# Two-layer trunk of gated feed-forward blocks and conv, recurrence and attention mixing

A Trainium2 kernel in Tile, and a series of changes to it. Each change is traced through the code, then its result is given.

The activations stay in SBUF feature-major in `xT`, and each of the two layers runs `ffn`, `mix` and `ffn` on them in Python-unrolled loops. `granule` loads weight rows by DMA and splits them into F32R high and low parts on ScalarE and VectorE. `mm3` then sums three TensorE products into PSUM banks tagged mm, sc, pt and po, which have 3, 2, 2 and 1 slots. `mix` computes a gated recurrence in chunks of 64 (`hgrn`), a causal attention with a decay term (`fox_attend`) and a three-tap convolution, then projects the results through `w_mix_out`. Semaphores follow from tracked reads and writes of tiles, a slot passes on when the last access of its earlier tile is done, and explicit edges in `table` and `act` keep activations behind their table load.

## The inputs

The reference program's inputs, by name, type and shape:

~~~text
x: float32 [1, 512, 1024]
ffn1_norm: float32 [2, 1024]
ffn1_w_in: float32 [2, 1024, 5632]
ffn1_w_out: float32 [2, 2816, 1024]
mix_norm: float32 [2, 1024]
w_mix_in: float32 [2, 1024, 3336]
conv_w: float32 [2, 3, 256]
hgrn_lb_logits: float32 [2, 256]
hgrn_out_gain: float32 [2, 64]
fox_q_gain: float32 [2, 64]
fox_k_gain: float32 [2, 64]
fox_f_bias: float32 [2, 8]
w_mix_out: float32 [2, 1024, 1024]
ffn2_norm: float32 [2, 1024]
ffn2_w_in: float32 [2, 1024, 5632]
ffn2_w_out: float32 [2, 2816, 1024]
~~~

## The kernel

This version passes the check below.

~~~python
from contextlib import ExitStack
import concourse.bass as bass
import concourse.tile as tile
from concourse import mybir
from concourse._compat import with_exitstack
from concourse.masks import make_identity
F32 = mybir.dt.float32
F32R = mybir.dt.float32r
BF16 = mybir.dt.bfloat16
U8 = mybir.dt.uint8
I32 = mybir.dt.int32
AF = mybir.ActivationFunctionType
ALU = mybir.AluOpType
AX = mybir.AxisListType
LNEXP = "natural_log_exp_and_others"
SILU = "silu_and_others"
NOSYNC = mybir.DependencyInfo(mybir.DependencyClass.NoSync, mybir.DependencyReason.DATA)
BANKS = {"mm": 3, "sc": 2, "pt": 2, "po": 1}
P = 128
T = 512
D = 1024
DEPTH = 2
KD = D // P
FF = 2816
NFF = FF // P
EPS = 1e-6
CH = 64
NCH = T // CH
HD = 64
NH = 8
C_X, C_B, C_C, H_Q, H_F, H_I, H_G = (256 * i for i in range(7))
F_Q, F_K, F_V, F_F = 1792, 2304, 2816, 3328
class Trunk:
    def __init__(self, ctx, tc):
        self.tc = tc
        self.nc = tc.nc
        nc = self.nc
        self.const = ctx.enter_context(tc.tile_pool(name="const", bufs=1))
        self.res = ctx.enter_context(tc.tile_pool(name="res", bufs=1))
        self.wp = ctx.enter_context(tc.tile_pool(name="wp", bufs=1))
        self.ps = ctx.enter_context(
            tc.tile_pool(name="ps", bufs=1, space=bass.MemoryType.PSUM)
        )
        self.ident = self.const.tile([P, P], F32, tag="ident", name="ident")
        make_identity(nc, self.ident)
        self.ones_mean = self.const.tile([P, P], F32, tag="ones_mean", name="ones_mean")
        nc.vector.memset(self.ones_mean, 1.0 / D)
        self.epsc = self.const.tile([P, 1], F32, tag="epsc", name="epsc")
        nc.vector.memset(self.epsc, EPS)
        self.xT = self.res.tile([P, KD, T], F32, tag="xT", name="xT")
        self.xh = [
            self.res.tile([P, T], F32R, tag=f"xh{k}", name=f"xh{k}") for k in range(KD)
        ]
        self.xl = [
            self.res.tile([P, T], F32R, tag=f"xl{k}", name=f"xl{k}") for k in range(KD)
        ]
        self.uid = 0
        self.ntog = 0
        self.tab, self.tab_users = None, []
        self.build_consts()
    def build_consts(self):
        nc = self.nc
        c = self.const
        self.ones_r = c.tile([1, P], F32, tag="ones_r", name="ones_r")
        nc.vector.memset(self.ones_r, 1.0)
        self.ones_blk = c.tile([P, P], F32, tag="ones_blk", name="ones_blk")
        nc.vector.memset(self.ones_blk, 0.0)
        for h in range(2):
            nc.vector.memset(self.ones_blk[64 * h : 64 * h + 64, 64 * h : 64 * h + 64], 1.0 / 64)
        self.smask = c.tile([P, T], F32, tag="smask", name="smask")
        nc.vector.memset(self.smask, 1.0)
        nc.vector.memset(self.smask.rearrange("p (c t) -> p c t", t=CH)[:, :, 0:1], 0.0)
        self.identb = c.tile([P, P], BF16, tag="identb", name="identb")
        nc.vector.tensor_copy(self.identb, self.ident)
        self.utri = c.tile([P, T], F32R, tag="utri", name="utri")
        self.maskb = c.tile([P, P], BF16, tag="maskb", name="maskb")
        self.lmask = c.tile([P, 6, P], U8, tag="lmask", name="lmask")
        with self.tc.tile_pool(name="ctmp", bufs=1) as tp:
            ft = tp.tile([P, P], I32, tag="ft", name="ft")
            pt = tp.tile([P, P], I32, tag="pt", name="pt")
            nc.gpsimd.iota(ft, pattern=[[1, P]], base=0, channel_multiplier=0)
            nc.gpsimd.iota(pt, pattern=[[0, P]], base=0, channel_multiplier=1)
            ftf = tp.tile([P, P], F32, tag="ftf", name="ftf")
            ptf = tp.tile([P, P], F32, tag="ptf", name="ptf")
            nc.vector.tensor_copy(ftf, ft)
            nc.vector.tensor_copy(ptf, pt)
            x = tp.tile([P, P], I32, tag="x", name="x")
            nc.vector.tensor_tensor(x, ft, pt, op=ALU.bitwise_xor)
            xf = tp.tile([P, P], F32, tag="xf", name="xf")
            nc.vector.tensor_copy(xf, x)
            later = tp.tile([P, P], F32, tag="later", name="later")
            nc.vector.tensor_tensor(later, ftf, ptf, op=ALU.is_gt)
            a = tp.tile([P, P], F32, tag="a", name="a")
            b = tp.tile([P, P], F32, tag="b", name="b")
            for l in range(1, 7):
                nc.vector.tensor_scalar(a, xf, scalar1=float(2 ** (l - 1)), scalar2=None, op0=ALU.is_ge)
                nc.vector.tensor_scalar(b, xf, scalar1=float(2**l), scalar2=None, op0=ALU.is_lt)
                nc.vector.tensor_mul(a, a, b)
                nc.vector.tensor_mul(self.lmask[:, l - 1, :], a, later)
            nc.vector.tensor_scalar(self.maskb, later, scalar1=-1e30, scalar2=None, op0=ALU.mult)
            nc.vector.tensor_tensor(self.utri[:, :P], ftf, ptf, op=ALU.is_ge)
            of = tp.tile([P, T - P], F32, tag="of", name="of")
            nc.vector.memset(of, 1.0)
            nc.vector.tensor_copy(self.utri[:, P:], of)
    def n(self, s):
        self.uid += 1
        return f"{s}_{self.uid}"
    def bank(self, tag):
        return self.ps.tile([P, T], F32, tag=tag, name=self.n(tag), bufs=BANKS[tag])
    def next4(self):
        self.ntog += 1
        return [self.bank(t) for t in (("mm", "mm", "mm", "po"), ("sc", "sc", "pt", "pt"))[self.ntog % 2]]
    def table(self, name):
        p = self.nc.scalar.preload_act_table_set(name)
        for user in self.tab_users:
            self.tc.add_manual_dep(p.ins, user, NOSYNC, reason="table order")
        self.tab_users = []
        self.tab = p.ins.name
    def act(self, out, in_, func, **kw):
        i = self.nc.scalar.activation(out, in_, func, **kw)
        if self.tab is not None:
            self.tc.add_manual_dep(i.ins, self.tab, NOSYNC, reason="table order")
        self.tab_users.append(i.ins.name)
    def granule(self, parts, kk):
        nc = self.nc
        st = self.wp.tile([P, 2, 520], F32, tag="st", name=self.n("st"), bufs=3)
        c = 0
        for ap in parts:
            w = ap.shape[1]
            nc.sync.dma_start(
                st[:, :kk, c : c + w], ap.rearrange("(k p) c -> p k c", p=P)
            )
            c += w
        res = []
        with self.tc.high_priority():
            step = kk if c * kk <= 528 else 1
            for j in range(0, kk, step):
                hi = self.wp.tile([P, 528], F32R, tag="hi", name=self.n("hi"), bufs=4)
                lo = self.wp.tile([P, 528], F32R, tag="lo", name=self.n("lo"), bufs=4)
                h3, l3 = (
                    a[:, : step * c].rearrange("p (k c) -> p k c", k=step) for a in (hi, lo)
                )
                nc.scalar.copy(h3, st[:, j : j + step, :c])
                nc.vector.tensor_sub(l3, st[:, j : j + step, :c], h3)
                res += [(h3[:, i, :], l3[:, i, :]) for i in range(step)]
        return res
    def mm3(self, acc, ah, al, bh, bl, first, last):
        nc = self.nc
        nc.tensor.matmul(acc, ah, bh, start=first, stop=False, skip_group_check=True)
        nc.tensor.matmul(acc, ah, bl, start=False, stop=False, skip_group_check=True)
        nc.tensor.matmul(acc, al, bh, start=False, stop=last, skip_group_check=True)
    def stream(self, jobs, parts_of, act, nk, mid=None):
        k = 0
        while k < nk:
            kk = min(2, nk - k)
            if mid is not None and k == 4:
                mid()
            rows = self.granule(parts_of(k, kk), kk)
            end = k + kk == nk
            order = (
                [(job, j) for job in jobs for j in range(kk)]
                if end
                else [(job, j) for j in range(kk) for job in jobs]
            )
            for (acc, cols, toks, *more), j in order:
                ah, al = act(k + j)
                hi, lo = rows[j]
                first, last = k + j == 0 and not more, end and j == kk - 1
                if toks is None:
                    self.mm3(acc, hi[:, cols], lo[:, cols], ah, al, first, last)
                else:
                    self.mm3(acc, ah[:, toks], al[:, toks], hi[:, cols], lo[:, cols], first, last)
            k += kk
    def xact(self, k):
        return self.xh[k], self.xl[k]
    def begin_norm(self, gain_ap):
        nc = self.nc
        self.gain = self.const.tile([P, KD], F32, tag="gain", name=self.n("gain"), bufs=2)
        nc.sync.dma_start(self.gain, gain_ap.rearrange("(k p) -> p k", p=P))
        self.sqacc = None
    def norm_part(self, j, pool):
        nc = self.nc
        xj = self.xT[:, j, :]
        nc.scalar.activation(self.xh[j], xj, AF.Copy, scale=self.gain[:, j : j + 1])
        nc.vector.scalar_tensor_tensor(
            out=self.xl[j], in0=xj, scalar=self.gain[:, j : j + 1], in1=self.xh[j],
            op0=ALU.mult, op1=ALU.subtract,
        )
        if j == 0:
            self.sqacc = self.res.tile([P, T], F32, tag="sqa", name=self.n("sqa"))
            nc.scalar.activation(self.sqacc, xj, AF.Square)
        else:
            sq = pool.tile([P, T], F32, tag="t", name=self.n("sq"), bufs=self.tb)
            nc.scalar.activation(sq, xj, AF.Square)
            nc.vector.tensor_add(self.sqacc, self.sqacc, sq)
    def rsqrt(self, out, v, r, t):
        nc = self.nc
        nc.scalar.activation(t, r, AF.Square)
        nc.vector.scalar_tensor_tensor(out=t, in0=v, scalar=EPS, in1=t, op0=ALU.add, op1=ALU.mult)
        nc.vector.tensor_scalar(t, t, scalar1=-0.5, scalar2=1.5, op0=ALU.mult, op1=ALU.add)
        nc.vector.tensor_mul(out, r, t)
    def end_norm(self, bank, pool):
        nc = self.nc
        nc.tensor.matmul(bank, self.ones_mean, self.sqacc, start=True, stop=True)
        r = pool.tile([P, T], F32, tag="t", name=self.n("nr"), bufs=self.tb)
        t = pool.tile([P, T], F32, tag="t", name=self.n("nt"), bufs=self.tb)
        self.table(LNEXP)
        self.act(r, bank, AF.Ln, bias=self.epsc)
        self.act(r, r, AF.Exp, scale=-0.5)
        self.inv = self.res.tile([P, T], F32, tag="inv", name=self.n("inv"))
        self.rsqrt(self.inv, bank, r, t)
    def ffn(self, w_in, w_out, next_gain):
        nc = self.nc
        tc = self.tc
        with tc.tile_pool(name=self.n("ffn"), bufs=1) as fp:
            self.tb = 3
            for half, (f0, nf) in enumerate(((0, 12), (12, NFF - 12))):
                gh, gl = {}, {}
                for f in range(f0, f0 + nf, 2):
                    banks = self.next4()
                    def parts(k, kk, f=f):
                        r = slice(k * P, (k + kk) * P)
                        return [
                            w_in[r, f * P : (f + 2) * P],
                            w_in[r, FF + f * P : FF + (f + 2) * P],
                        ]
                    self.stream(
                        [(bk, slice(c, c + P), None) for bk, c in zip(banks, (0, 256, 128, 384))],
                        parts, self.xact, KD,
                        (lambda: self.end_norm(self.bank("pt" if self.ntog % 2 == 0 else "mm"), fp))
                        if half == 0 and f == 0 else None,
                    )
                    if half == 0 and f == 0:
                        self.table(SILU)
                    for i in range(2):
                        pg, pu = banks[2 * i], banks[2 * i + 1]
                        gi = fp.tile([P, T], F32, tag="gi", name=self.n("gi"), bufs=2)
                        ui = fp.tile([P, T], F32, tag="ui", name=self.n("ui"), bufs=2)
                        nc.vector.tensor_mul(gi, pg, self.inv)
                        nc.vector.tensor_mul(ui, pu, self.inv)
                        self.act(gi, gi, AF.Silu)
                        nc.vector.tensor_mul(ui, gi, ui)
                        q = f + i - f0
                        gh[q] = fp.tile([P, T], F32R, tag=f"gh{q}", name=self.n("gh"))
                        gl[q] = fp.tile([P, T], F32R, tag=f"gl{q}", name=self.n("gl"))
                        nc.scalar.copy(gh[q], ui)
                        nc.vector.tensor_sub(gl[q], ui, gh[q])
                if half == 1 and next_gain is not None:
                    self.begin_norm(next_gain)
                for dg in range(2):
                    banks = self.next4()
                    def parts(k, kk, dg=dg):
                        r = slice((f0 + k) * P, (f0 + k + kk) * P)
                        return [w_out[r, dg * 512 : (dg + 1) * 512]]
                    self.stream(
                        [(bk, slice(c, c + P), None) for bk, c in zip(banks, (0, 128, 256, 384))],
                        parts, lambda k: (gh[k], gl[k]), nf,
                    )
                    for i in range(4):
                        j = dg * 4 + i
                        xj = self.xT[:, j, :]
                        nc.vector.scalar_tensor_tensor(
                            out=xj, in0=banks[i], scalar=0.5, in1=xj,
                            op0=ALU.mult, op1=ALU.add,
                        )
                        if half == 1 and next_gain is not None:
                            self.norm_part(j, fp)
    def lower_bounds(self, logits):
        nc = self.nc
        with self.tc.tile_pool(name="lbt", bufs=1) as tp:
            lg = tp.tile([P, DEPTH, 2], F32, tag="lg", name="lg")
            nc.sync.dma_start(lg, logits.rearrange("l (r p) -> p l r", p=P))
            m = tp.tile([P, 2], F32, tag="m", name="m")
            nc.vector.tensor_copy(m, lg[:, 0, :])
            for l in range(1, DEPTH):
                nc.vector.tensor_max(m, m, lg[:, l, :])
            e = tp.tile([P, DEPTH, 2], F32, tag="e", name="e")
            for l in range(DEPTH):
                nc.vector.tensor_sub(e[:, l, :], lg[:, l, :], m)
            self.act(e, e, AF.Exp)
            s = tp.tile([P, 2], F32, tag="s", name="s")
            nc.vector.tensor_copy(s, e[:, 0, :])
            for l in range(1, DEPTH):
                nc.vector.tensor_add(s, s, e[:, l, :])
            nc.vector.reciprocal(s, s)
            for l in range(DEPTH):
                nc.vector.tensor_mul(e[:, l, :], e[:, l, :], s)
            self.lb = self.const.tile([P, DEPTH, 2], F32, tag="lb", name="lb")
            self.lb1 = self.const.tile([P, DEPTH, 2], F32, tag="lb1", name="lb1")
            cum = tp.tile([P, 2], F32, tag="cum", name="cum")
            nc.vector.tensor_copy(cum, e[:, 0, :])
            for l in range(DEPTH):
                if l:
                    nc.vector.tensor_add(cum, cum, e[:, l, :])
                d = tp.tile([P, 2], F32, tag="d", name="d", bufs=2)
                nc.vector.tensor_sub(d, cum, e[:, 0, :])
                nc.vector.tensor_scalar(
                    self.lb[:, l, :], d, scalar1=0.0, scalar2=1.0, op0=ALU.max, op1=ALU.min
                )
                nc.vector.tensor_scalar(
                    self.lb1[:, l, :], self.lb[:, l, :], scalar1=-1.0, scalar2=1.0,
                    op0=ALU.mult, op1=ALU.add,
                )
    def mix(self, l, w, w_out, conv_w, out_gain, q_gain, k_gain, f_bias, next_gain):
        nc, tc = self.nc, self.tc
        FM2 = [slice(0, P), slice(P, 2 * P)]
        TOK = [slice(c, c + P) for c in (0, 128, 256, 384)]
        with tc.tile_pool(name=self.n("mix"), bufs=1) as mp:
            col = lambda name, n: mp.tile([P, n], F32, tag=name, name=self.n(name))
            pair = lambda p, tag, dt=F32: [
                p.tile([P, T], dt, tag=f"{tag}{i}", name=self.n(tag)) for i in range(2)
            ]
            self.yh = pair(mp, "cyh", F32R) + pair(mp, "hyh", F32R)
            self.yl = pair(mp, "cyl", F32R) + pair(mp, "hyl", F32R)
            og, qkg, fb, cw = col("og", 1), col("qkg", 1), col("fb", NH), col("cw", 6)
            as_col = lambda v: v.rearrange("(p o) -> p o", o=1)
            for h in range(2):
                nc.gpsimd.dma_start(og[64 * h : 64 * h + 64, :], as_col(out_gain))
            nc.gpsimd.dma_start(qkg[:64, :], as_col(q_gain))
            nc.gpsimd.dma_start(qkg[64:, :], as_col(k_gain))
            nc.vector.tensor_scalar(qkg[:64, :], qkg[:64, :], scalar1=HD**-0.5, scalar2=None, op0=ALU.mult)
            nc.gpsimd.dma_start(fb, f_bias.partition_broadcast(P))
            for i in range(3):
                nc.gpsimd.dma_start(
                    cw[:, 2 * i : 2 * i + 2], conv_w[i].rearrange("(c p) -> p c", p=P)
                )
            def cols(*spans):
                return lambda k, kk: [w[k * P : (k + kk) * P, a : a + n] for a, n in spans]
            def features(spans, banks, mid=None):
                bs = [self.bank(t) for t in banks]
                self.stream(
                    [(b, c, None) for b, c in zip(bs, FM2)], cols(*spans), self.xact, KD, mid
                )
                return bs
            def tokens(a):
                bs = [self.bank("mm") for _ in range(2)]
                jobs = []
                for i in range(4):
                    acc = bs[i // 2][:, 256 * (i % 2) : 256 * (i % 2) + 256]
                    jobs.append((acc, slice(0, 256), TOK[i]) + ((False,) if i % 2 else ()))
                self.stream(jobs, cols((a, 256)), self.xact, KD)
                return bs
            with tc.tile_pool(name=self.n("hg"), bufs=1) as hp:
                self.tb = 8
                bz = features([(H_F, 256)], ("mm", "mm"))
                bg = features([(H_G, 256)], ("mm", "po"), lambda: self.end_norm(self.bank("pt"), hp))
                inv = self.inv
                z, q, sg = pair(hp, "z"), pair(hp, "q"), pair(hp, "sg")
                for i in range(2):
                    nc.vector.tensor_mul(z[i], bz[i], inv)
                for i in range(2):
                    nc.vector.tensor_mul(sg[i], bg[i], inv)
                self.table(SILU)
                for i in range(2):
                    self.act(sg[i], sg[i], AF.Silu)
                self.table(LNEXP)
                ib = self.bank("pt")
                for i in range(4):
                    nc.tensor.matmul(
                        ib[:, i : i + 1], inv[0:1, TOK[i]], self.ones_r[0:1, 0:1],
                        start=True, stop=True,
                    )
                self.invc, self.inv2 = col("invc", 4), col("inv2", 4)
                nc.vector.tensor_copy(self.invc, ib[:, 0:4])
                nc.vector.scalar_tensor_tensor(
                    out=self.inv2, in0=self.invc, scalar=1.0 / HD, in1=self.invc,
                    op0=ALU.mult, op1=ALU.mult,
                )
                bq = features([(H_Q, 256)], ("mm", "mm"))
                for i in range(2):
                    nc.vector.tensor_mul(q[i], bq[i], inv)
                bv = [self.bank(t) for t in ("mm", "mm", "mm", "po")]
                self.stream(
                    [(bv[i][:, :264], slice(0, 264), TOK[i]) for i in range(4)],
                    cols((H_I, 256), (F_F, 8)), self.xact, KD,
                )
                v = hp.tile([P, 4, 256], F32, tag="v", name=self.n("v"))
                zf = mp.tile([P, 4, NH], F32, tag="zf", name=self.n("zf"))
                for i in range(4):
                    nc.scalar.activation(
                        v[:, i, :], bv[i][:, :256], AF.Copy, scale=self.invc[:, i : i + 1]
                    )
                    nc.vector.scalar_tensor_tensor(
                        out=zf[:, i, :], in0=bv[i][:, 256:264], scalar=self.invc[:, i : i + 1],
                        in1=fb, op0=ALU.mult, op1=ALU.add,
                    )
                run = [self.hgrn(l, pr, hp, z[pr], q[pr], v, sg[pr], og) for pr in range(2)]
                while run:
                    for g in list(run):
                        if next(g, "end") == "end":
                            run.remove(g)
                self.fox_decay(mp, zf)
                half = [self.fox_qkv(mp, hf, tokens, TOK) for hf in range(1)]
            with tc.tile_pool(name=self.n("at"), bufs=1) as ap_:
                self.tb = 3
                self.yh += pair(ap_, "fyh0", F32R) + pair(ap_, "fyh1", F32R)
                self.yl += pair(ap_, "fyl0", F32R) + pair(ap_, "fyl1", F32R)
                self.fox_attend(ap_, 0, half[0], qkg)
                half.append(self.fox_qkv(mp, 1, tokens, TOK))
                self.fox_attend(ap_, 1, half[1], qkg)
                inv2 = ap_.tile([P, T], F32, tag="t", name=self.n("iv2"), bufs=self.tb)
                nc.scalar.activation(inv2, inv, AF.Square)
                for i in range(2):
                    bx, bc = features([(C_X + i * P, P), (C_C + i * P, P)], ("mm", "mm"))
                    self.conv_in(ap_, i, bx, bc, inv2, cw)
                bb = features([(C_B, 256)], ("mm", "mm"))
                for i in range(2):
                    self.conv_out(ap_, i, bb[i])
                self.begin_norm(next_gain)
                self.ntog = 0
                for dg in range(4):
                    banks = [self.bank(t) for t in (("mm", "mm"), ("sc", "sc"), ("pt", "pt"), ("mm", "po"))[dg]]
                    self.stream(
                        [(bk, c, None) for bk, c in zip(banks, FM2)],
                        lambda k, kk, dg=dg: [
                            w_out[k * P : (k + kk) * P, dg * 256 : (dg + 1) * 256]
                        ],
                        lambda k: (self.yh[k], self.yl[k]), KD,
                    )
                    for i in range(2):
                        j = dg * 2 + i
                        nc.vector.tensor_add(self.xT[:, j, :], banks[i], self.xT[:, j, :])
                        self.norm_part(j, ap_)
    def conv_in(self, pool, i, px, pc, inv2, cw):
        nc = self.nc
        u = pool.tile([P, T], F32, tag="t", name=self.n("cu"), bufs=self.tb)
        y = pool.tile([P, T], F32, tag=f"cy{i}", name=self.n("cy"))
        nc.scalar.copy(y, px)
        nc.vector.tensor_mul(u, pc, inv2)
        nc.vector.tensor_mul(u, u, y)
        tap = lambda j: cw[:, 2 * j + i : 2 * j + i + 1]
        nc.scalar.activation(y, u, AF.Copy, scale=tap(2))
        nc.vector.scalar_tensor_tensor(
            out=y[:, 1:], in0=u[:, : T - 1], scalar=tap(1), in1=y[:, 1:], op0=ALU.mult, op1=ALU.add
        )
        nc.vector.scalar_tensor_tensor(
            out=y[:, 2:], in0=u[:, : T - 2], scalar=tap(0), in1=y[:, 2:], op0=ALU.mult, op1=ALU.add
        )
        self.cy = getattr(self, "cy", {})
        self.cy[i] = y
    def conv_out(self, pool, i, pb):
        nc = self.nc
        y = self.cy[i]
        u = pool.tile([P, T], F32, tag="t", name=self.n("cu"), bufs=self.tb)
        nc.vector.tensor_mul(u, pb, self.inv)
        nc.vector.tensor_mul(u, y, u)
        nc.scalar.copy(self.yh[i], u)
        nc.vector.tensor_sub(self.yl[i], u, self.yh[i])
    def hgrn(self, l, pr, hp, z, q, v, sg, og):
        nc = self.nc
        tmp = lambda: hp.tile([P, T], F32, tag="t", name=self.n("t"), bufs=self.tb)
        own = lambda tag, shape: hp.tile(shape, F32, tag=f"{tag}{pr}", name=self.n(tag))
        lb, lb1 = self.lb[:, l, pr : pr + 1], self.lb1[:, l, pr : pr + 1]
        h, t, n = tmp(), tmp(), tmp()
        nc.vector.tensor_scalar(h, z, scalar1=0.0, scalar2=0.5, op0=ALU.min, op1=ALU.mult)
        nc.vector.tensor_sub(t, h, z)
        self.act(h, h, AF.Exp)
        self.act(n, t, AF.Exp)
        lf, k, b = own("lf", [P, T]), own("k", [P, T]), own("b", [P, T])
        nc.vector.scalar_tensor_tensor(out=lf, in0=n, scalar=lb, in1=h, op0=ALU.mult, op1=ALU.add)
        nc.vector.tensor_add(n, n, h)
        self.act(lf, lf, AF.Ln)
        self.act(n, n, AF.Ln)
        nc.vector.tensor_sub(lf, lf, n)
        nc.vector.tensor_tensor_scan(b, self.smask, lf, 0.0, op0=ALU.mult, op1=ALU.add)
        nc.vector.tensor_sub(t, t, n)
        self.act(t, t, AF.Exp)
        nc.scalar.activation(k, t, AF.Copy, scale=lb1)
        yield
        b3 = b.rearrange("p (c t) -> p c t", t=CH)
        kd = tmp()
        nc.vector.tensor_sub(
            kd.rearrange("p (c t) -> p c t", t=CH),
            b3[:, :, CH - 1 : CH].to_broadcast([P, NCH, CH]), b3,
        )
        self.act(kd, kd, AF.Exp)
        nc.vector.tensor_mul(kd, kd, k)
        tb = self.bank("pt")
        for i in range(4):
            nc.tensor.transpose(tb[:, i * P : (i + 1) * P], kd[:, i * P : (i + 1) * P], self.ident)
        kt = tmp()
        nc.scalar.copy(kt, tb)
        dc = own("dc", [P, NCH])
        self.act(dc, b3[:, :, CH - 1], AF.Exp)
        nc.vector.memset(dc[:, 0:1], 0.0)
        qe = own("qe", [P, T])
        self.act(qe, b, AF.Exp)
        nc.vector.tensor_mul(qe, qe, q)
        yield
        U, dec, S = tmp(), tmp(), own("S", [P, HD, NCH])
        U3, dec3 = (a.rearrange("p (v c) -> p v c", c=NCH) for a in (U, dec))
        for par in range(2):
            ub = self.bank("pt")
            r = slice(CH * par, CH * par + CH)
            for hh in range(2):
                o = slice(64 * hh, 64 * hh + 64)
                for i in range(4):
                    nc.tensor.matmul(
                        ub[o, i * HD : (i + 1) * HD],
                        kt[r, i * P + 64 * hh : i * P + 64 * hh + 64],
                        v[r, i, pr * P + 64 * hh : pr * P + 64 * hh + 64], start=True, stop=True,
                    )
            nc.scalar.copy(
                U3[:, :, par::2], ub[:, :256].rearrange("p (i v) -> p v i", i=4)
            )
        nc.scalar.copy(dec3, dc.unsqueeze(1).to_broadcast([P, HD, NCH]))
        nc.vector.tensor_tensor_scan(
            S.rearrange("p v c -> p (v c)"), dec, U, 0.0, op0=ALU.mult, op1=ALU.add
        )
        yield
        A = own("A", [P, 2, 4, P])
        for lev in range(7):
            if lev == 0:
                eq, ek = q, k
            else:
                e = tmp()
                blk = lambda a: a.rearrange("p (n two w) -> p n two w", two=2, w=2 ** (lev - 1))
                if lev == 1:
                    nc.scalar.copy(blk(e)[:, :, 0, :], blk(k)[:, :, 0, :])
                    self.act(blk(e)[:, :, 1, :], blk(lf)[:, :, 1, :], AF.Exp)
                else:
                    nb, w = T >> lev, 2 ** (lev - 1)
                    b4 = b.rearrange("p (n s) -> p n s", s=2 * w)
                    nc.vector.tensor_sub(
                        e.rearrange("p (n s) -> p n s", s=2 * w), b4,
                        b4[:, :, w - 1 : w].to_broadcast([P, nb, 2 * w]),
                    )
                    self.act(blk(e)[:, :, 0, :], blk(e)[:, :, 0, :], AF.Exp, scale=-1.0)
                    self.act(blk(e)[:, :, 1, :], blk(e)[:, :, 1, :], AF.Exp)
                    nc.vector.tensor_mul(blk(e)[:, :, 0, :], blk(e)[:, :, 0, :], blk(k)[:, :, 0, :])
                nc.vector.tensor_mul(blk(e)[:, :, 1, :], blk(e)[:, :, 1, :], blk(q)[:, :, 1, :])
                eq = ek = e
            for hh in range(2):
                sb = self.bank("sc")
                r = slice(64 * hh, 64 * hh + 64)
                for i in range(4):
                    c = slice(i * P, (i + 1) * P)
                    nc.tensor.matmul(sb[:, c], ek[r, c], eq[r, c], start=True, stop=True)
                s3 = sb.rearrange("p (i t) -> p i t", i=4)
                if lev == 0:
                    nc.vector.tensor_mul(
                        A[:, hh], s3, self.ident.unsqueeze(1).to_broadcast([P, 4, P])
                    )
                else:
                    nc.vector.copy_predicated(
                        A[:, hh], self.lmask[:, lev - 1 : lev, :].to_broadcast([P, 4, P]), s3
                    )
            yield
        ob = self.bank("po")
        for i in range(4):
            for hh in range(2):
                o = slice(64 * hh, 64 * hh + 64)
                nc.tensor.matmul(
                    ob[o, i * P : (i + 1) * P],
                    v[:, i, pr * P + 64 * hh : pr * P + 64 * hh + 64],
                    A[:, hh, i, :], start=True, stop=False, skip_group_check=True,
                )
                for c in (2 * i, 2 * i + 1):
                    if c:
                        nc.tensor.matmul(
                            ob[o, c * CH : (c + 1) * CH], S[o, :, c - 1],
                            qe[o, c * CH : (c + 1) * CH],
                            start=False, stop=c % 2 == 1, skip_group_check=True,
                        )
        o, sq, r, t = tmp(), tmp(), tmp(), tmp()
        nc.scalar.activation(sq, ob, AF.Square)
        nc.scalar.copy(o, ob)
        mb = self.bank("pt")
        nc.tensor.matmul(mb, self.ones_blk, sq, start=True, stop=True)
        self.act(r, mb, AF.Ln, bias=self.epsc)
        self.act(r, r, AF.Exp, scale=-0.5)
        self.rsqrt(r, mb, r, t)
        nc.vector.tensor_mul(o, o, r)
        nc.vector.scalar_tensor_tensor(out=o, in0=o, scalar=og, in1=sg, op0=ALU.mult, op1=ALU.mult)
        nc.scalar.copy(self.yh[2 + pr], o)
        nc.vector.tensor_sub(self.yl[2 + pr], o, self.yh[2 + pr])
    def fox_decay(self, mp, zf):
        nc = self.nc
        a = mp.tile([P, 4, NH], F32, tag="fa", name=self.n("fa"))
        lf = mp.tile([P, 4, NH], F32, tag="fl", name=self.n("fl"))
        nc.vector.scalar_tensor_tensor(out=a, in0=zf, scalar=-1.0, in1=zf, op0=ALU.mult, op1=ALU.min)
        self.act(a, a, AF.Exp)
        self.act(a, a, AF.Ln, bias=1.0)
        nc.vector.scalar_tensor_tensor(out=lf, in0=zf, scalar=0.0, in1=a, op0=ALU.min, op1=ALU.subtract)
        lh = mp.tile([P, 4, NH], F32R, tag="flh", name=self.n("flh"))
        ll = mp.tile([P, 4, NH], F32R, tag="fll", name=self.n("fll"))
        nc.scalar.copy(lh, lf)
        nc.vector.tensor_sub(ll, lf, lh)
        cb = self.bank("pt")
        for j in range(4):
            for part in (lh, ll):
                nc.tensor.matmul(
                    cb[:NH, j * P :], part[:, j, :], self.utri[:, : T - j * P],
                    start=j == 0 and part is lh, stop=j == 3 and part is ll,
                )
        self.negc = mp.tile([NH, 2, T], F32R, tag="negc", name=self.n("negc"))
        nc.scalar.activation(self.negc[:, 0, :], cb[:NH, :], AF.Copy, scale=-1.0)
        nc.vector.scalar_tensor_tensor(
            out=self.negc[:, 1, :], in0=cb[:NH, :], scalar=-1.0, in1=self.negc[:, 0, :],
            op0=ALU.mult, op1=ALU.subtract,
        )
    def fox_qkv(self, mp, hf, tokens, TOK):
        nc = self.nc
        qk = mp.tile([P, 4, 4, 2, HD], F32, tag="qk", name=self.n("qk"), bufs=2)
        for w, a in enumerate((F_Q, F_K)):
            for bi, bank in enumerate(tokens(a + 256 * hf)):
                src = bank.rearrange("p (i h d) -> p i h d", i=2, h=4)
                s8 = lambda tag: mp.tile([P, 2, 4], F32, tag=tag, name=self.n(tag), bufs=2)
                out = qk[:, 2 * bi : 2 * bi + 2, :, w, :]
                m, r, t = s8("fm"), s8("fr"), s8("ft")
                nc.scalar.activation(out, src, AF.Square)
                nc.vector.reduce_sum(m, out, axis=AX.X)
                bc = lambda c: c[:, 2 * bi : 2 * bi + 2].unsqueeze(2).to_broadcast([P, 2, 4])
                nc.vector.tensor_mul(m, m, bc(self.inv2))
                self.act(r, m, AF.Ln, bias=self.epsc)
                self.act(r, r, AF.Exp, scale=-0.5)
                self.rsqrt(r, m, r, t)
                nc.vector.tensor_mul(r, r, bc(self.invc))
                nc.vector.tensor_mul(out, src, r.unsqueeze(3).to_broadcast([P, 2, 4, HD]))
        V = mp.tile([P, 4, 4, 2, HD], F32R, tag="V", name=self.n("V"), bufs=2)
        for bi, bank in enumerate(tokens(F_V + 256 * hf)):
            for i in (2 * bi, 2 * bi + 1):
                src = bank[:, 256 * (i % 2) : 256 * (i % 2) + 256].rearrange("p (h d) -> p h d", d=HD)
                sc = self.invc[:, i : i + 1]
                nc.scalar.activation(V[:, i, :, 0, :], src, AF.Copy, scale=sc)
                nc.vector.scalar_tensor_tensor(
                    out=V[:, i, :, 1, :], in0=src, scalar=sc, in1=V[:, i, :, 0, :],
                    op0=ALU.mult, op1=ALU.subtract,
                )
        return qk, V
    def fox_prep(self, pool, h, qk, g):
        nc = self.nc
        tl = lambda p, tag: pool.tile([p, T], F32R, tag=tag, name=self.n(tag), bufs=2)
        QA, QB, KA, KB = tl(P, "QA"), tl(66, "QB"), tl(P, "KA"), tl(66, "KB")
        nc.gpsimd.dma_start(KB[64:66, :], self.negc[h : h + 1, :, :])
        nc.scalar.copy(QB[64:66, :], self.smask[64:66, 1:2].to_broadcast([2, T]))
        b = self.bank("pt")
        for i in range(4):
            nc.tensor.transpose(
                b[:, i * P : (i + 1) * P], qk[:, i, h % 4].rearrange("p w d -> p (w d)"), self.ident
            )
        nc.scalar.activation(QA[:64, :], b[:64, :], AF.Copy, scale=g[:64, :])
        nc.scalar.activation(KA[64:, :], b[64:, :], AF.Copy, scale=g[64:, :])
        nc.gpsimd.dma_start(QB[:64, :], QA[:64, :])
        nc.gpsimd.dma_start(KA[:64, :], KA[64:, :])
        nc.vector.scalar_tensor_tensor(
            out=QA[64:, :], in0=b[:64, :], scalar=g[:64, :], in1=QA[:64, :],
            op0=ALU.mult, op1=ALU.subtract,
        )
        nc.vector.scalar_tensor_tensor(
            out=KB[:64, :], in0=b[64:, :], scalar=g[64:, :], in1=KA[64:, :],
            op0=ALU.mult, op1=ALU.subtract,
        )
        return QA, QB, KA, KB
    def fox_attend(self, pool, hf, qkv, g):
        nc = self.nc
        qk, V = qkv
        tl = lambda tag, n: pool.tile([P, T], F32, tag=tag, name=self.n(tag), bufs=n)
        def scores(ops, i):
            QA, QB, KA, KB = ops
            c, n = slice(i * P, (i + 1) * P), (i + 1) * P
            sb = self.bank("sc")
            nc.tensor.matmul(sb[:, :n], QA[:, c], KA[:, :n], start=True, stop=False)
            nc.tensor.matmul(sb[:, :n], QB[:, c], KB[:, :n], start=False, stop=False)
            nc.tensor.matmul(sb[:, c], self.identb, self.maskb, start=False, stop=True)
            s1 = lambda tag: pool.tile([P, 1], F32, tag=tag, name=self.n(tag), bufs=3)
            nm, rs = s1("nm"), s1("rs")
            nc.vector.tensor_reduce(nm, sb[:, :n], axis=AX.X, op=ALU.max, negate=True)
            pb = tl("P", 3)
            self.act(pb[:, :n], sb[:, :n], AF.Exp, bias=nm, accum_out=rs)
            nc.vector.reciprocal(rs, rs)
            nc.vector.tensor_scalar(pb[:, :n], pb[:, :n], scalar1=rs, scalar2=None, op0=ALU.mult)
            return pb
        heads = range(4 * hf, 4 * hf + 4)
        items = [(h, i) for h in heads for i in range(4)]
        ops = {heads[0]: self.fox_prep(pool, heads[0], qk, g)}
        pb = {items[0]: scores(ops[heads[0]], 0)}
        for n, (h, i) in enumerate(items):
            if i == 1 and h + 1 in heads:
                ops[h + 1] = self.fox_prep(pool, h + 1, qk, g)
            if n + 1 < len(items):
                h2, i2 = items[n + 1]
                pb[h2, i2] = scores(ops[h2], i2)
            if i % 2 == 0:
                PH, PL = (
                    pool.tile([P, 4, 2, P], F32R, tag=t_, name=self.n(t_), bufs=2)
                    for t_ in ("PH", "PL")
                )
            if i == 0:
                ob = self.bank("po")
            tb = self.bank("pt")
            p = pb.pop((h, i))
            for j in range(i + 1):
                nc.tensor.transpose(tb[:, j * P : (j + 1) * P], p[:, j * P : (j + 1) * P], self.ident)
            t3 = tb.rearrange("p (j t) -> p j t", j=4)[:, : i + 1, :]
            nc.scalar.copy(PH[:, : i + 1, i % 2, :], t3)
            nc.vector.tensor_sub(PL[:, : i + 1, i % 2, :], t3, PH[:, : i + 1, i % 2, :])
            if i % 2 == 0:
                continue
            t0 = (i - 1) * P
            for j in range(i + 1):
                u = 1 if j == i else 0
                for part in (PH, PL):
                    nc.tensor.matmul(
                        ob[:, t0 + u * P : t0 + 2 * P],
                        V[:, j, h % 4].rearrange("p a d -> p (a d)"),
                        part[:, j, u:, :].rearrange("p i t -> p (i t)"),
                        start=j == 0 and part is PH, stop=j == i and part is PL,
                    )
            if i < 3:
                continue
            r = slice(64 * (h % 2), 64 * (h % 2) + 64)
            if h % 2 == 0:
                fo = tl("fo", 1)
            ft = tl("t", self.tb)
            nc.scalar.copy(ft[r, :], ob[64:, :])
            nc.vector.tensor_add(fo[r, :], ob[:64, :], ft[r, :])
            if h % 2:
                kt = 4 + h // 2
                nc.scalar.copy(self.yh[kt], fo)
                nc.vector.tensor_sub(self.yl[kt], fo, self.yh[kt])
    def load_x(self, x, gain):
        nc = self.nc
        with self.tc.tile_pool(name="xin", bufs=1) as xp:
            self.tb = 2
            xs = [xp.tile([P, D], F32, tag=f"xs{i}", name=f"xs{i}") for i in range(4)]
            for i in range(4):
                (nc.sync, nc.scalar)[i % 2].dma_start(xs[i], x[0, i * P : (i + 1) * P, :])
            self.begin_norm(gain)
            for j in range(KD):
                b = self.bank("mm" if j % 2 else "sc")
                for i in range(4):
                    nc.tensor.transpose(
                        b[:, i * P : (i + 1) * P], xs[i][:, j * P : (j + 1) * P], self.ident
                    )
                nc.scalar.copy(self.xT[:, j, :], b)
                self.norm_part(j, xp)
    def store_x(self, out):
        nc = self.nc
        with self.tc.tile_pool(name="xout", bufs=1) as xp:
            for i in range(4):
                for h in range(2):
                    b = self.bank("mm")
                    for q in range(4):
                        nc.tensor.transpose(
                            b[:, q * P : (q + 1) * P],
                            self.xT[:, h * 4 + q, i * P : (i + 1) * P], self.ident,
                        )
                    o = xp.tile([P, 512], F32, tag="o", name=self.n("o"), bufs=4)
                    if h:
                        nc.vector.tensor_copy(o, b)
                    else:
                        nc.scalar.copy(o, b)
                    nc.sync.dma_start(
                        out[0, i * P : (i + 1) * P, h * 512 : (h + 1) * 512], o
                    )
@with_exitstack
def trunk_kernel(
    ctx, tc, x, ffn1_norm, ffn1_w_in, ffn1_w_out, mix_norm, w_mix_in, conv_w,
    hgrn_lb_logits, hgrn_out_gain, fox_q_gain, fox_k_gain, fox_f_bias, w_mix_out,
    ffn2_norm, ffn2_w_in, ffn2_w_out, out,
):
    k = Trunk(ctx, tc)
    k.load_x(x, ffn1_norm[0])
    k.lower_bounds(hgrn_lb_logits)
    for l in range(DEPTH):
        k.ffn(ffn1_w_in[l], ffn1_w_out[l], mix_norm[l])
        k.mix(
            l, w_mix_in[l], w_mix_out[l], conv_w[l], hgrn_out_gain[l], fox_q_gain[l],
            fox_k_gain[l], fox_f_bias[l], ffn2_norm[l],
        )
        k.ffn(ffn2_w_in[l], ffn2_w_out[l], ffn1_norm[l + 1] if l + 1 < DEPTH else None)
    k.store_x(out)
_INS = [
    "x", "ffn1_norm", "ffn1_w_in", "ffn1_w_out", "mix_norm", "w_mix_in", "conv_w",
    "hgrn_lb_logits", "hgrn_out_gain", "fox_q_gain", "fox_k_gain", "fox_f_bias",
    "w_mix_out", "ffn2_norm", "ffn2_w_in", "ffn2_w_out",
]
def kernel(**inputs):
    import numpy as np
    import concourse.bacc as bacc
    from concourse.bass_utils import run_bass_kernel_spmd
    nc = bacc.Bacc("TRN2", target_bir_lowering=False, num_devices=1)
    arrays, args = {}, []
    for name in _INS:
        a = np.ascontiguousarray(inputs[name])
        arrays[f"in_{name}_dram"] = a
        args.append(
            nc.dram_tensor(
                f"in_{name}_dram", a.shape, mybir.dt.from_np(a.dtype), kind="ExternalInput"
            ).ap()
        )
    out = nc.dram_tensor("out_0_dram", (1, T, D), F32, kind="ExternalOutput").ap()
    with tile.TileContext(nc) as tc:
        trunk_kernel(tc, *args, out)
    r = run_bass_kernel_spmd(nc, [arrays], core_ids=[0])
    return r.results[0]["out_0_dram"]
~~~

## The check

Each version is built for the chip and then run in the instruction-level simulator with its race detector on. The run must end, and the outputs must be finite and agree with the reference within bounds. A version can fail by a data race (a PSUM bank conflict among them), a semaphore race, a deadlock, NaN or inf, wrong values, a read of memory that it has not written, or a refusal by the build. The simulator fills memory that was never written with NaN and refuses most reads of bytes that still belong to an earlier tile. Tile gives a tile its slot at its first write; tiles of one tag take their slots in the order in which the code first writes them, while other ready work may be reordered; a deadlock over slots is found when the kernel is built.

## Change 1, to the kernel above

~~~diff
--- before.py
+++ after.py
@@ -723,18 +723,24 @@
         nc = self.nc
         with self.tc.tile_pool(name="xin", bufs=1) as xp:
             self.tb = 2
-            xs = [xp.tile([P, D], F32, tag=f"xs{i}", name=f"xs{i}") for i in range(4)]
-            for i in range(4):
-                (nc.sync, nc.scalar)[i % 2].dma_start(xs[i], x[0, i * P : (i + 1) * P, :])
+            xs = []
+            for c in range(4):
+                t = xp.tile([P, 4, 256], F32, tag=f"xs{c}", name=f"xs{c}")
+                (nc.sync, nc.scalar)[c % 2].dma_start(
+                    t, x[0, :, c * 256 : (c + 1) * 256].rearrange("(i p) d -> p i d", p=P)
+                )
+                xs.append(t)
             self.begin_norm(gain)
             for j in range(KD):
-                b = self.bank("mm" if j % 2 else "sc")
+                b = self.bank(("mm", "sc", "pt")[j % 3])
                 for i in range(4):
                     nc.tensor.transpose(
-                        b[:, i * P : (i + 1) * P], xs[i][:, j * P : (j + 1) * P], self.ident
+                        b[:, i * P : (i + 1) * P],
+                        xs[j // 2][:, i, (j % 2) * P : (j % 2) * P + P], self.ident,
                     )
                 nc.scalar.copy(self.xT[:, j, :], b)
                 self.norm_part(j, xp)
+            self.build_consts()
     def store_x(self, out):
         nc = self.nc
         with self.tc.tile_pool(name="xout", bufs=1) as xp:
~~~

The change loads x as four column chunks instead of four row blocks, rotates the transposes over the mm, sc and pt banks, and adds a build_consts call at the end of load_x. Two things are to be checked: whether each xs slice holds the token and feature block its transpose needs, and whether every const tile of that call can take its single slot with no reader left on an earlier tile.

Chunk `c` puts x[0, 128i + p, 256c + d] at `t[p, i, d]`, because the source is rearranged by `"(i p) d -> p i d"` with p = 128 and i = 4. The transpose for `j` reads chunk `j // 2` at column `(j % 2) * P`, which is feature 256(j // 2) + 128(j % 2) = 128j, for tokens 128i onward. For j = 5 that is chunk 2, features 640 to 767. Each slice therefore holds its block. The eight `b` tiles use mm three times, sc three times and pt twice. Only j = 7 finds its slots used, and it needs one sc tile drained by its own `nc.scalar.copy(self.xT[:, j, :], b)`.

`const` has `bufs=1`, and `__init__` has already filled `ones_r`, `ones_blk`, `smask`, `identb`, `utri`, `maskb` and `lmask`. Between the two calls, `load_x` and `norm_part` touch `ident`, `gain`, `xh`, `xl` and `sqacc`, none of them in that list. Each earlier tile thus has only writes inside the first `build_consts`, and its slot waits for those alone. The second call rebinds every `self` name, so `mix` reads the new tiles.

Verdict: it passes the check.

Result: the version passed the check.

## Change 2, on top of change 1

~~~diff
--- before.py
+++ after.py
@@ -57,7 +57,6 @@
         self.uid = 0
         self.ntog = 0
         self.tab, self.tab_users = None, []
-        self.build_consts()
     def build_consts(self):
         nc = self.nc
         c = self.const
@@ -301,6 +300,15 @@
                     self.lb1[:, l, :], self.lb[:, l, :], scalar1=-1.0, scalar2=1.0,
                     op0=ALU.mult, op1=ALU.add,
                 )
+            one = tp.tile([P, DEPTH, 2], F32, tag="one", name="one")
+            nc.vector.tensor_scalar(
+                one, self.lb1, scalar1=0.0, scalar2=-1e30, op0=ALU.is_equal, op1=ALU.mult
+            )
+            nc.vector.tensor_scalar(
+                self.lb1, self.lb1, scalar1=2.0**-40, scalar2=None, op0=ALU.max
+            )
+            self.act(self.lb1, self.lb1, AF.Ln)
+            nc.vector.tensor_add(self.lb1, self.lb1, one)
     def mix(self, l, w, w_out, conv_w, out_gain, q_gain, k_gain, f_bias, next_gain):
         nc, tc = self.nc, self.tc
         FM2 = [slice(0, P), slice(P, 2 * P)]
@@ -464,17 +472,20 @@
         nc.vector.tensor_sub(lf, lf, n)
         nc.vector.tensor_tensor_scan(b, self.smask, lf, 0.0, op0=ALU.mult, op1=ALU.add)
         nc.vector.tensor_sub(t, t, n)
-        self.act(t, t, AF.Exp)
-        nc.scalar.activation(k, t, AF.Copy, scale=lb1)
+        self.act(k, t, AF.Exp, bias=lb1)
+        kb = own("kb", [P, T])
+        nc.vector.scalar_tensor_tensor(
+            out=kb, in0=t, scalar=lb1, in1=b, op0=ALU.add, op1=ALU.subtract
+        )
         yield
         b3 = b.rearrange("p (c t) -> p c t", t=CH)
         kd = tmp()
-        nc.vector.tensor_sub(
+        nc.vector.tensor_add(
             kd.rearrange("p (c t) -> p c t", t=CH),
-            b3[:, :, CH - 1 : CH].to_broadcast([P, NCH, CH]), b3,
+            b3[:, :, CH - 1 : CH].to_broadcast([P, NCH, CH]),
+            kb.rearrange("p (c t) -> p c t", t=CH),
         )
         self.act(kd, kd, AF.Exp)
-        nc.vector.tensor_mul(kd, kd, k)
         tb = self.bank("pt")
         for i in range(4):
             nc.tensor.transpose(tb[:, i * P : (i + 1) * P], kd[:, i * P : (i + 1) * P], self.ident)
@@ -510,40 +521,49 @@
         yield
         A = own("A", [P, 2, 4, P])
         for lev in range(7):
+            w = 2**lev // 2
+            half = lambda a, i: a.rearrange("p (n two w) -> p n two w", two=2, w=w)[:, :, i, :]
             if lev == 0:
                 eq, ek = q, k
             else:
                 e = tmp()
-                blk = lambda a: a.rearrange("p (n two w) -> p n two w", two=2, w=2 ** (lev - 1))
+                ref = b.rearrange("p (n s) -> p n s", s=2 * w)[:, :, w - 1 : w].to_broadcast(
+                    [P, T // (2 * w), w]
+                )
                 if lev == 1:
-                    nc.scalar.copy(blk(e)[:, :, 0, :], blk(k)[:, :, 0, :])
-                    self.act(blk(e)[:, :, 1, :], blk(lf)[:, :, 1, :], AF.Exp)
+                    nc.scalar.copy(half(e, 0), half(k, 0))
+                    self.act(half(e, 1), half(lf, 1), AF.Exp)
                 else:
-                    nb, w = T >> lev, 2 ** (lev - 1)
-                    b4 = b.rearrange("p (n s) -> p n s", s=2 * w)
-                    nc.vector.tensor_sub(
-                        e.rearrange("p (n s) -> p n s", s=2 * w), b4,
-                        b4[:, :, w - 1 : w].to_broadcast([P, nb, 2 * w]),
-                    )
-                    self.act(blk(e)[:, :, 0, :], blk(e)[:, :, 0, :], AF.Exp, scale=-1.0)
-                    self.act(blk(e)[:, :, 1, :], blk(e)[:, :, 1, :], AF.Exp)
-                    nc.vector.tensor_mul(blk(e)[:, :, 0, :], blk(e)[:, :, 0, :], blk(k)[:, :, 0, :])
-                nc.vector.tensor_mul(blk(e)[:, :, 1, :], blk(e)[:, :, 1, :], blk(q)[:, :, 1, :])
+                    nc.vector.tensor_add(half(e, 0), half(kb, 0), ref)
+                    nc.vector.tensor_sub(half(e, 1), half(b, 1), ref)
+                    self.act(e, e, AF.Exp)
+                nc.vector.tensor_mul(half(e, 1), half(e, 1), half(q, 1))
                 eq = ek = e
             for hh in range(2):
                 sb = self.bank("sc")
                 r = slice(64 * hh, 64 * hh + 64)
                 for i in range(4):
                     c = slice(i * P, (i + 1) * P)
-                    nc.tensor.matmul(sb[:, c], ek[r, c], eq[r, c], start=True, stop=True)
-                s3 = sb.rearrange("p (i t) -> p i t", i=4)
+                    if lev == 0:
+                        nc.tensor.matmul(sb[:, c], ek[r, c], eq[r, c], start=True, stop=True)
+                    else:
+                        nc.tensor.matmul(
+                            sb[:, i * 64 : (i + 1) * 64], ek[r, c], half(eq[r, c], 1),
+                            start=True, stop=True,
+                        )
                 if lev == 0:
                     nc.vector.tensor_mul(
-                        A[:, hh], s3, self.ident.unsqueeze(1).to_broadcast([P, 4, P])
+                        A[:, hh], sb.rearrange("p (i t) -> p i t", i=4),
+                        self.ident.unsqueeze(1).to_broadcast([P, 4, P]),
                     )
                 else:
+                    g = 64 // w
                     nc.vector.copy_predicated(
-                        A[:, hh], self.lmask[:, lev - 1 : lev, :].to_broadcast([P, 4, P]), s3
+                        half(A[:, hh].rearrange("p i t -> p (i t)"), 1).rearrange(
+                            "p (i n) w -> p i n w", i=4
+                        ),
+                        half(self.lmask[:, lev - 1, :], 1).unsqueeze(1).to_broadcast([P, 4, g, w]),
+                        sb[:, :256].rearrange("p (i n w) -> p i n w", i=4, w=w),
                     )
             yield
         ob = self.bank("po")
@@ -632,8 +652,8 @@
         nc = self.nc
         tl = lambda p, tag: pool.tile([p, T], F32R, tag=tag, name=self.n(tag), bufs=2)
         QA, QB, KA, KB = tl(P, "QA"), tl(66, "QB"), tl(P, "KA"), tl(66, "KB")
-        nc.gpsimd.dma_start(KB[64:66, :], self.negc[h : h + 1, :, :])
-        nc.scalar.copy(QB[64:66, :], self.smask[64:66, 1:2].to_broadcast([2, T]))
+        nc.sync.dma_start(KB[64:66, :].bitcast(F32), self.negc[h : h + 1, :, :].bitcast(F32))
+        nc.gpsimd.memset(QB[64:66, :], 1.0)
         b = self.bank("pt")
         for i in range(4):
             nc.tensor.transpose(
@@ -641,8 +661,8 @@
             )
         nc.scalar.activation(QA[:64, :], b[:64, :], AF.Copy, scale=g[:64, :])
         nc.scalar.activation(KA[64:, :], b[64:, :], AF.Copy, scale=g[64:, :])
-        nc.gpsimd.dma_start(QB[:64, :], QA[:64, :])
-        nc.gpsimd.dma_start(KA[:64, :], KA[64:, :])
+        nc.sync.dma_start(QB[:64, :].bitcast(F32), QA[:64, :].bitcast(F32))
+        nc.sync.dma_start(KA[:64, :].bitcast(F32), KA[64:, :].bitcast(F32))
         nc.vector.scalar_tensor_tensor(
             out=QA[64:, :], in0=b[:64, :], scalar=g[:64, :], in1=QA[:64, :],
             op0=ALU.mult, op1=ALU.subtract,
~~~

The change calls build_consts only in load_x, folds lb1 into hgrn's exponents through kb, computes only later-half score columns at levels 1 to 6, and moves fox_prep's DMAs to sync through F32 views. Two things are to be checked: whether the compacted sb columns match the halves of A and lmask in copy_predicated, and whether KA, QB and KB, filled in part through F32 views, are valid F32R matmul operands.

For `lev` from 1 to 6, `half(eq[r, c], 1)` has 64/w groups of w columns, so block `i` fills 64 columns of `sb` at `i * 64`, and four blocks fill 256. `sb[:, :256]` is read as (i, n, w) with n = 64/w. The later half of the flattened `A[:, hh]` has 256/w groups, split by `i=4` into 64/w, and the `lmask` half has `g = 64 // w`. At lev 6, w = 32 and g = 2. `lmask` is set only where the token is later than the key and bit lev − 1 is their highest difference, so the token lies in half 1. The columns match.

`QA, QB, KA, KB` are F32R tiles. The three sync DMAs view both sides as F32 and are plain copies. `nc.gpsimd.memset(QB[64:66, :], 1.0)` has no view, so its output is F32R. MEMSET deposits a constant's bits and has no float32r output; the other F32R writers here are converting instructions, such as `nc.vector.tensor_copy(self.utri[:, P:], of)`. The first `fox_prep`, for head 0 of layer 0, reaches this line, and the build cannot emit it.

Verdict: the build refuses it.

Result: the version was refused by the build.

~~~text
AssertionError: memset: ap has dtype dt.float32r, which MEMSET cannot write (the compiler back end fails NEFF generation with NCC_IXCG864, an ISA check); memset a float32 bitcast of the access pattern instead, ap.bitcast(dt.float32), which fills it with the constant's float32 bits (a float32r matmul truncates the low 12 mantissa bits of whatever the tile holds)
  line 794, in trunk_kernel: k.mix(
  line 406, in mix: self.fox_attend(ap_, 0, half[0], qkg)
  line 696, in fox_attend: ops = {heads[0]: self.fox_prep(pool, heads[0], qk, g)}
  line 656, in fox_prep: nc.gpsimd.memset(QB[64:66, :], 1.0)
~~~

## Change 3, on top of change 1

~~~diff
--- before.py
+++ after.py
@@ -57,7 +57,6 @@
         self.uid = 0
         self.ntog = 0
         self.tab, self.tab_users = None, []
-        self.build_consts()
     def build_consts(self):
         nc = self.nc
         c = self.const
@@ -301,6 +300,15 @@
                     self.lb1[:, l, :], self.lb[:, l, :], scalar1=-1.0, scalar2=1.0,
                     op0=ALU.mult, op1=ALU.add,
                 )
+            one = tp.tile([P, DEPTH, 2], F32, tag="one", name="one")
+            nc.vector.tensor_scalar(
+                one, self.lb1, scalar1=0.0, scalar2=-1e30, op0=ALU.is_equal, op1=ALU.mult
+            )
+            nc.vector.tensor_scalar(
+                self.lb1, self.lb1, scalar1=2.0**-40, scalar2=None, op0=ALU.max
+            )
+            self.act(self.lb1, self.lb1, AF.Ln)
+            nc.vector.tensor_add(self.lb1, self.lb1, one)
     def mix(self, l, w, w_out, conv_w, out_gain, q_gain, k_gain, f_bias, next_gain):
         nc, tc = self.nc, self.tc
         FM2 = [slice(0, P), slice(P, 2 * P)]
@@ -464,17 +472,20 @@
         nc.vector.tensor_sub(lf, lf, n)
         nc.vector.tensor_tensor_scan(b, self.smask, lf, 0.0, op0=ALU.mult, op1=ALU.add)
         nc.vector.tensor_sub(t, t, n)
-        self.act(t, t, AF.Exp)
-        nc.scalar.activation(k, t, AF.Copy, scale=lb1)
+        self.act(k, t, AF.Exp, bias=lb1)
+        kb = own("kb", [P, T])
+        nc.vector.scalar_tensor_tensor(
+            out=kb, in0=t, scalar=lb1, in1=b, op0=ALU.add, op1=ALU.subtract
+        )
         yield
         b3 = b.rearrange("p (c t) -> p c t", t=CH)
         kd = tmp()
-        nc.vector.tensor_sub(
+        nc.vector.tensor_add(
             kd.rearrange("p (c t) -> p c t", t=CH),
-            b3[:, :, CH - 1 : CH].to_broadcast([P, NCH, CH]), b3,
+            b3[:, :, CH - 1 : CH].to_broadcast([P, NCH, CH]),
+            kb.rearrange("p (c t) -> p c t", t=CH),
         )
         self.act(kd, kd, AF.Exp)
-        nc.vector.tensor_mul(kd, kd, k)
         tb = self.bank("pt")
         for i in range(4):
             nc.tensor.transpose(tb[:, i * P : (i + 1) * P], kd[:, i * P : (i + 1) * P], self.ident)
@@ -510,40 +521,49 @@
         yield
         A = own("A", [P, 2, 4, P])
         for lev in range(7):
+            w = 2**lev // 2
+            half = lambda a, i: a.rearrange("p (n two w) -> p n two w", two=2, w=w)[:, :, i, :]
             if lev == 0:
                 eq, ek = q, k
             else:
                 e = tmp()
-                blk = lambda a: a.rearrange("p (n two w) -> p n two w", two=2, w=2 ** (lev - 1))
+                ref = b.rearrange("p (n s) -> p n s", s=2 * w)[:, :, w - 1 : w].to_broadcast(
+                    [P, T // (2 * w), w]
+                )
                 if lev == 1:
-                    nc.scalar.copy(blk(e)[:, :, 0, :], blk(k)[:, :, 0, :])
-                    self.act(blk(e)[:, :, 1, :], blk(lf)[:, :, 1, :], AF.Exp)
+                    nc.scalar.copy(half(e, 0), half(k, 0))
+                    self.act(half(e, 1), half(lf, 1), AF.Exp)
                 else:
-                    nb, w = T >> lev, 2 ** (lev - 1)
-                    b4 = b.rearrange("p (n s) -> p n s", s=2 * w)
-                    nc.vector.tensor_sub(
-                        e.rearrange("p (n s) -> p n s", s=2 * w), b4,
-                        b4[:, :, w - 1 : w].to_broadcast([P, nb, 2 * w]),
-                    )
-                    self.act(blk(e)[:, :, 0, :], blk(e)[:, :, 0, :], AF.Exp, scale=-1.0)
-                    self.act(blk(e)[:, :, 1, :], blk(e)[:, :, 1, :], AF.Exp)
-                    nc.vector.tensor_mul(blk(e)[:, :, 0, :], blk(e)[:, :, 0, :], blk(k)[:, :, 0, :])
-                nc.vector.tensor_mul(blk(e)[:, :, 1, :], blk(e)[:, :, 1, :], blk(q)[:, :, 1, :])
+                    nc.vector.tensor_add(half(e, 0), half(kb, 0), ref)
+                    nc.vector.tensor_sub(half(e, 1), half(b, 1), ref)
+                    self.act(e, e, AF.Exp)
+                nc.vector.tensor_mul(half(e, 1), half(e, 1), half(q, 1))
                 eq = ek = e
             for hh in range(2):
                 sb = self.bank("sc")
                 r = slice(64 * hh, 64 * hh + 64)
                 for i in range(4):
                     c = slice(i * P, (i + 1) * P)
-                    nc.tensor.matmul(sb[:, c], ek[r, c], eq[r, c], start=True, stop=True)
-                s3 = sb.rearrange("p (i t) -> p i t", i=4)
+                    if lev == 0:
+                        nc.tensor.matmul(sb[:, c], ek[r, c], eq[r, c], start=True, stop=True)
+                    else:
+                        nc.tensor.matmul(
+                            sb[:, i * 64 : (i + 1) * 64], ek[r, c], half(eq[r, c], 1),
+                            start=True, stop=True,
+                        )
                 if lev == 0:
                     nc.vector.tensor_mul(
-                        A[:, hh], s3, self.ident.unsqueeze(1).to_broadcast([P, 4, P])
+                        A[:, hh], sb.rearrange("p (i t) -> p i t", i=4),
+                        self.ident.unsqueeze(1).to_broadcast([P, 4, P]),
                     )
                 else:
+                    g = 64 // w
                     nc.vector.copy_predicated(
-                        A[:, hh], self.lmask[:, lev - 1 : lev, :].to_broadcast([P, 4, P]), s3
+                        half(A[:, hh].rearrange("p i t -> p (i t)"), 1).rearrange(
+                            "p (i n) w -> p i n w", i=4
+                        ),
+                        half(self.lmask[:, lev - 1, :], 1).unsqueeze(1).to_broadcast([P, 4, g, w]),
+                        sb[:, :256].rearrange("p (i n w) -> p i n w", i=4, w=w),
                     )
             yield
         ob = self.bank("po")
@@ -632,8 +652,8 @@
         nc = self.nc
         tl = lambda p, tag: pool.tile([p, T], F32R, tag=tag, name=self.n(tag), bufs=2)
         QA, QB, KA, KB = tl(P, "QA"), tl(66, "QB"), tl(P, "KA"), tl(66, "KB")
-        nc.gpsimd.dma_start(KB[64:66, :], self.negc[h : h + 1, :, :])
-        nc.scalar.copy(QB[64:66, :], self.smask[64:66, 1:2].to_broadcast([2, T]))
+        nc.sync.dma_start(KB[64:66, :], self.negc[h : h + 1, :, :])
+        nc.gpsimd.memset(QB[64:66, :], 1.0)
         b = self.bank("pt")
         for i in range(4):
             nc.tensor.transpose(
@@ -641,8 +661,8 @@
             )
         nc.scalar.activation(QA[:64, :], b[:64, :], AF.Copy, scale=g[:64, :])
         nc.scalar.activation(KA[64:, :], b[64:, :], AF.Copy, scale=g[64:, :])
-        nc.gpsimd.dma_start(QB[:64, :], QA[:64, :])
-        nc.gpsimd.dma_start(KA[:64, :], KA[64:, :])
+        nc.sync.dma_start(QB[:64, :], QA[:64, :])
+        nc.sync.dma_start(KA[:64, :], KA[64:, :])
         nc.vector.scalar_tensor_tensor(
             out=QA[64:, :], in0=b[:64, :], scalar=g[:64, :], in1=QA[:64, :],
             op0=ALU.mult, op1=ALU.subtract,
~~~

The change calls build_consts only in load_x, folds lb1 into hgrn's exponents through kb, computes only later-half score columns at levels 1 to 6, and moves fox_prep's DMAs to the sync queue with F32R operands. Two things are to be checked: whether the sync queue can carry DMAs whose source and destination are both F32R, and whether exponents built from kb and ref stay finite and equal the former products with k.

`negc` is allocated as `[NH, 2, T], F32R`, and `tl(66, "KB")` is F32R too. `nc.sync.dma_start(KB[64:66, :], self.negc[h : h + 1, :, :])` passes both without a view. The Trainium skill's page "DMA: Bandwidth & Descriptors" states that a float32r source is read as float32, so a float32r destination always casts, and that only DMAs issued from gpsimd may cast. Sync issues on the hardware path, so this copy is illegal there, and the `QB` and `KA` copies have the same pair of types. The first `fox_attend` calls `fox_prep` for head 0, and this is its first DMA. The next line, `nc.gpsimd.memset(QB[64:66, :], 1.0)`, is a second fault, since MEMSET cannot write F32R; it stands later in program order.

The exponents hold. `kb` is t + ln(1 − lb) − b, so exp(kb + ref) equals k·exp(ref − b). `b` falls within a chunk, so ref − b in half 0 and b − ref in half 1 are at most 0. Where 1 − lb is 0, −1e30 is finite and its exponential is 0. The build stops at the `KB` DMA.

Verdict: the build refuses it.

Result: the version was refused by the build.

~~~text
ValueError: only gpsimd can initiate dmas that cast (dtypes that differ, or float32r to float32r), but attempted to cast in_=AP(tensor=Tile(name='negc_690_3811', shape=VecI64([128, 2, 512]), dtype=dt.float32r, base_partition=0, manual_sbuf_range=None, manual_base_name=None, donated_from=None), offset=0, ap=[[1024, 1], [512, 2], [1, 512]], const_val=None, runtime_checks=(), dep_tracking_offset=None) to out=AP(tensor=Tile(name='KB_759_4261', shape=VecI64([128, 512]), dtype=dt.float32r, base_partition=0, manual_sbuf_range=None, manual_base_name=None, donated_from=None), offset=32768, ap=[[512, 2], [1, 512]], const_val=None, runtime_checks=(), dep_tracking_offset=None)
  line 794, in trunk_kernel: k.mix(
  line 406, in mix: self.fox_attend(ap_, 0, half[0], qkg)
  line 696, in fox_attend: ops = {heads[0]: self.fox_prep(pool, heads[0], qk, g)}
[cut]
~~~
